# A change to a kernel

A Trainium2 kernel in raw Bass. Each change is traced through the code before it is run; then its result is given, and at the end why.

## The inputs

From the reference program:

~~~python
D_MODEL = 2048
BATCH = 1
SEQ = 256
DEPTH = 1
CHUNK = 64
D_MIX = D_MODEL
D_LRU = D_MIX // 2
D_POOL = D_MIX - D_LRU
LRU_HEADS = 16
LRU_HEAD_DIM = D_LRU // LRU_HEADS
CONV_WIDTH = 4
LRU_C = 8.0
POOL_WINDOWS = (2, 4, 8, 16)
POOL_GROUPS = len(POOL_WINDOWS)
POOL_GROUP_DIM = D_POOL // POOL_GROUPS
D_FF = ((8 * D_MODEL + 3 * 256 - 1) // (3 * 256)) * 256
N_MOD = 6
EPS = 1e-6
N_HEADS_MLA = 8
Q_LORA_RANK = 512
KV_LORA_RANK = 512
QK_NOPE_DIM = 128
QK_ROPE_DIM = 64
QK_HEAD_DIM = QK_NOPE_DIM + QK_ROPE_DIM
V_HEAD_DIM = 128
MLA_WIDTH = N_HEADS_MLA * V_HEAD_DIM
N_HEADS_SB = 8
SB_HEAD_DIM = 128
SB_WIDTH = N_HEADS_SB * SB_HEAD_DIM
D_FF_2 = -(-8 * D_MODEL // (3 * 256)) * 256
D_IN = Q_LORA_RANK + KV_LORA_RANK + QK_ROPE_DIM + 3 * SB_WIDTH + 2 * D_MODEL
Q_BLOCK = 128
ROPE_THETA = 10000.0
_drawn_inputs = setup_inputs
def setup_inputs(seed=0):
    out = dict(first_inputs(seed))
    for name, value in second_inputs(seed + 1).items():
        if name != "x":
            out[name + "_2"] = value
    return out
def setup_inputs(seed=0):
    import zlib
    import numpy as np
    out = dict(_drawn_inputs(seed))
    spreads = {}
    factors = {'g_norm_mix': 3.612,
     'b_conv': 4.468,
     'b_rg_a': 8.0,
     'b_rg_i': 8.0,
     'ls_pool': 2.705,
     'g_norm_ffn': 3.661,
     'g_norm1_2': 7.178,
     'g_norm2_2': 4.204,
     'g_q_latent_2': 8.0,
     'g_kv_latent_2': 8.0,
     'g_q_head_2': 8.0,
     'g_k_head_2': 8.0}
    for name, (base, spread) in spreads.items():
        noise = np.random.default_rng([zlib.crc32(name.encode()), seed]).standard_normal(out[name].shape)
        drawn = base * np.exp(spread * noise) if base else spread * noise
        out[name] = __import__('jax').numpy.asarray(drawn.astype(out[name].dtype))
    for name, factor in factors.items():
        out[name] = (out[name] * factor).astype(out[name].dtype)
    return out
~~~

## The kernel

This version passes the check below. Parts that the changes do not touch are left out, as marked.

~~~python
import numpy as np
from contextlib import ExitStack
import concourse.bass as bass
from concourse import mybir
F32 = mybir.dt.float32
F32R = mybir.dt.float32r
I32 = mybir.dt.int32
ALU = mybir.AluOpType
ACT = mybir.ActivationFunctionType
AX_X = mybir.AxisListType.X
T = 256
D = 2048
P = 128
KT = D // P
D_FF = 5632
# ... lines 16 to 18 left out
COLS = 512
ADA_COLS = 1024
NF = D_FF // COLS
# ... lines 22 to 33 left out
U_WIN1, U_WOUT1, U_FFN1, U_WIN2, U_KPE, U_GATES, U_LAT, U_PROJ, U_WOUT2, U_FFN2 = 0, 24, 40, 172, 204, 205, 237, 244, 260, 276
N_UNITS = 408
ND = NF - 1
A_FFN1, B_FFN1, C_FFN1 = 4 + 2 * ND, 4, 2 + 2 * ND
A_WIN2, B_WIN2 = A_FFN1 + 8, B_FFN1 + 8
LAT = [("A", 8), ("B", 12), ("C", 16), ("A", 0), ("B", 4), ("A", 20), ("B", 24)]
# ... lines 40 to 42 left out
MERGED = (2, 3, 0, 1)
Q_WIN1, Q_LAT, Q_PROJ_B, Q_PROJ_A, Q_WOUT2 = 0, 4, 6, 8, 10
NATIVE = ((0, 24), (2 * U_WOUT1, 2 * U_FFN1))
def native_before(s):
    return sum(max(0, min(s, last) - first) for first, last in NATIVE)
# ... lines 48 to 53 left out
    m = (at - ADA_OUT) % 12
    return m if m < 4 else 4 + m
def ada_uses(at):
    return sum(ada_slot(n) == ada_slot(at) for n in range(at))
def ada_last(at):
    return max(n for n in range(at) if ada_slot(n) == ada_slot(at))
W_OUT1 = [(0, 2), (0, 3), (1, 2), (1, 3), (2, 2), (2, 3), (0, 0), (0, 1), (1, 0), (1, 1), (2, 0), (2, 1),
          (3, 2), (3, 3), (3, 0), (3, 1)]
W_OUT1_PAIR = "BACB"
PIECES = [(0, 0), (1, 0), (0, 1), (1, 1), (2, 0), (2, 1), (3, 0), (3, 1)]
H_ORDER = (0, 2, 1, 3, 4, 5, 6, 7)
DOWN_LAST = [(0, 0), (0, 1), (1, 0), (1, 1), (0, 2), (1, 2), (0, 3), (1, 3)]
RING3 = ((2 * U_FFN1, 2 * U_WIN2 + 30), (2 * U_WOUT2 + 8, 2 * N_UNITS))
def ring(s):
    if s < 26:
        return s % 2, s
    for first, last in RING3:
        if first <= s < last:
            if s < first + 3:
                return (s - first) % 3, s - 47 if first == 2 * U_FFN1 else 2
            return (s - first) % 3, 3
    return s % 2, 2
class Count:
    def __init__(self):
        self.at, self.start, self.per, self.turn = 0, 0, 0, None
    def enter(self, turn, per):
        self.start, self.per, self.turn = self.at, per, turn
    def leave(self, turns):
        assert self.at - self.start == self.per, (self.at - self.start, self.per)
        self.at, self.per = self.start + self.per * turns, 0
    def value(self, more=0, times=1, over=1):
        n = (self.at + more) // over * times
        if not self.per:
            return n
        assert self.per % over == 0
        return self.turn * (self.per // over * times) + n
class Counts:
    def __init__(self):
        self.unit, self.sub = Count(), Count()
        self.A, self.B, self.C = Count(), Count(), Count()
        self.ada, self.ada_group = Count(), Count()
        self.gate, self.hid = Count(), Count()
        self.quad, self.chain = Count(), Count()
        self.all = dict(unit=self.unit, sub=self.sub, A=self.A, B=self.B, C=self.C, ada=self.ada,
                        ada_group=self.ada_group, gate=self.gate, hid=self.hid, quad=self.quad, chain=self.chain)
    def enter(self, turn, **per):
        for name, count in self.all.items():
            count.enter(turn, per.get(name, 0))
    def leave(self, turns):
        for count in self.all.values():
            count.leave(turns)
ADA_AFTER = {n: [first + k * (last - first) // 15 for k in range(KT)] for n, first, last in ((16, 1, 13), (24, 3, 18))}
ADA_REST = [(n, k) for n in range(4, 10) for k in range(KT)]
ADA_BEFORE = 12
ADA_IN_W_IN = {s: 2 if s > 10 else int(s in (7, 10)) for s in range(2, 24)}
ADA_FIRST = ADA_BEFORE + sum(ADA_IN_W_IN.values())
SUM_IN_W_OUT = {9: 6, 17: 7, 26: 8}
ROW_TURN_IN_W_OUT = 6
def build(nc, x, c_rows, positions, rows_src, weights, ada_w, base_const, att_const, rg_a, rg_i, w_pool, out):
    w_in, w_out, w_gate, w_up, w_down, w_in2, w_uq, w_ukv, w_pa, w_pb, w_out2, w_ffin2, w_ffout2 = weights
    with ExitStack() as ctx:
# ... lines 115 to 139 left out
        YF = place("YF", [P, KT, T])
        RAW = [place(f"RAW{i}", [P, 4, COLS]) for i in range(4)]
        WHI = [place(f"WHI{i}", [P, 2, COLS], F32R) for i in range(2)]
        WLO = [place(f"WLO{i}", [P, 2, COLS], F32R) for i in range(2)]
        WHI.append(WHI2)
        WLO.append(WLO2)
# ... lines 146 to 164 left out
        CON = tiles(64, 7)
        CS = [tiles(71, 1), tiles(72, 1)]
        PS = [ctx.enter_context(nc.psum_tensor(f"PS{i}", [P, 2, 512], F32)) for i in range(4)]
        PAIR = dict(A=PS[0], B=PS[1], C=PS[2], D=PS[3])
# ... lines 169 to 193 left out
        SUM8 = SM[:, 16:24]
        TINY = SM[:, 63:64]
        SUMS = SS.rearrange("p (g t n) -> p g t n", g=2, t=2)
        chunk = lambda t, n: t[:, :, n * 512:(n + 1) * 512]
        row = lambda t, n: t[:, n * 512:(n + 1) * 512].rearrange("p (a b) -> p a b", a=1).to_broadcast([P, 2, 512])
        KR = lambda hp, a: 28 + 2 * (hp % 2) + a
        gf_at = COL["g_norm_final"]
        gf_row = next(src for block_at, r, n, c0, c1, src in rows_src if (block_at * P + r, n) == (gf_at, KT))\
            .rearrange("(o r) n -> o (r n)", o=1)
        sem = lambda n: ctx.enter_context(nc.semaphore(n))
        raw_in = [sem(f"raw_in{i}") for i in range(4)]
        hi_done, lo_done, pe_sub = sem("hi_done"), sem("lo_done"), sem("pe_sub")
        pe_tb = sem("pe_tb")
        free = {p: sem(f"free_{p}") for p in "ABC"}
        ada_in = [sem(f"ada_in{i}") for i in range(16)]
        ada_op, ada_red, ada_bias = sem("ada_op"), sem("ada_red"), sem("ada_bias")
        yf_quad, h_hi, h_quad = sem("yf_quad"), sem("h_hi"), sem("h_quad")
        xhat, x_turned, xt_in, mc_done = sem("xhat"), sem("x_turned"), sem("xt_in"), sem("mc_done")
        ft_in, h_tb, x_half = sem("ft_in"), sem("h_tb"), sem("x_half")
        ft_two, h_two = sem("ft_two"), sem("h_two")
        act_chain, dve_chain, pool_chain = sem("act_chain"), sem("dve_chain"), sem("pool_chain")
        mix_w, base_in, c_in, con_in, pos_in, rows_in, x_rows = (
            sem(n) for n in ("mix_w", "base_in", "c_in", "con_in", "pos_in", "rows_in", "x_rows"))
        c_t, prm_t, prm_ready, praw_zero, cact = (
            sem(n) for n in ("c_t", "prm_t", "prm_ready", "praw_zero", "cact"))
        sq_ready, ms_ready, rt_ready = (sem(n) for n in ("sq_ready", "ms_ready", "rt_ready"))
        x_step, x_gained, gf_in = sem("x_step"), sem("x_gained"), sem("gf_in")
        row_mm, row_ev, row_out, gt_row = sem("row_mm"), sem("row_ev"), sem("row_out"), sem("gt_row")
        gate_done, up_done, hid_t, hid_hi, hid_lo = (
            sem(n) for n in ("gate_done", "up_done", "hid_t", "hid_hi", "hid_lo"))
        conv_step, lam_done, c8_done, rg_mm, rg_sig, a_done, tanh_done, gelu_done, m2_done, root_done = (
            sem(n) for n in ("conv_step", "lam_done", "c8_done", "rg_mm", "rg_sig", "a_done", "tanh_done",
                             "gelu_done", "m2_done", "root_done"))
        conv_first, ix_done = sem("conv_first"), sem("ix_done")
        bands, pooled_mm, pooled, pool_mm, pool_ev = (
            sem(n) for n in ("bands", "pooled_mm", "pooled", "pool_mm", "pool_ev"))
        lat_sq, lat_ss, lat_ms, lat_rt, lat_ev, ang_done, trig_done = (
            sem(n) for n in ("lat_sq", "lat_ss", "lat_ms", "lat_rt", "lat_ev", "ang_done", "trig_done"))
        lat_folded, hd_folded = sem("lat_folded"), sem("hd_folded")
        z_mm, z_dve, z_act, sp_done, u_mm, w_dve, a_act, y_mm, y_ev = (
            sem(n) for n in ("z_mm", "z_dve", "z_act", "sp_done", "u_mm", "w_dve", "a_act", "y_mm", "y_ev"))
        hd_sq, hd_ss, hd_ms, hd_rt, rope_in, rope_swap, hd_scaled = (
            sem(n) for n in ("hd_sq", "hd_ss", "hd_ms", "hd_rt", "rope_in", "rope_swap", "hd_scaled"))
        s_mm, s_dve, p_act, p_dve, pt_mm, pt_ev, o_mm, o_ev = (
            sem(n) for n in ("s_mm", "s_dve", "p_act", "p_dve", "pt_mm", "pt_ev", "o_mm", "o_ev"))
        s_out = sem("s_out")
        tiny_set = sem("tiny_set")
        m_turned = sem("m_turned")
        ctx.enter_context(nc.allow_non_contiguous_dma("column blocks of the weights"))
        block = ctx.enter_context(nc.Block())
        @block.sync
        def _(sp):
            c = Counts()
            def slot_free():
                last = 2 * (c.unit.at - 4)
                if any(first <= last < end for first, end in NATIVE):
                    sp.wait_ge(pe_sub, last + 2)
                elif last >= 0:
                    sp.wait_ge(lo_done, c.unit.value(-3, times=2) - native_before(last))
                c.unit.at += 1
                return (c.unit.at - 1) % 4
            def load(w, k, col):
                slot = slot_free()
                sp.dma_start(RAW[slot][:, :, :], w[:, bass.ds(k, 4), bass.ds(col, COLS)]).then_inc(raw_in[slot], 16)
            def group(w, col, kq=4):
                for q in range(kq):
                    load(w, 4 * q, col)
            def row_to_dram(k):
                sp.wait_ge(row_ev, k + 1)
                sp.dma_start(row_dram[k:k + 1, :].rearrange("o (r n) -> (o r) n", n=P), ROW16[:, :]).then_inc(row_out, 16)
            def row_from_dram(k, freed, value):
                sp.wait_ge(freed, value)
                sp.wait_ge(row_out, 16 * (k + 1))
                sp.dma_start(GT_ROW, row_dram[k:k + 1, :].to_broadcast([P, D])).then_inc(gt_row, 16)
            def ffn(k, wg, gcol, wu, ucol, wd):
                def gate_up(i):
                    group(wg, gcol + i * COLS)
                    group(wu, ucol + i * COLS)
                def down(i):
                    for n in range(4):
                        load(wd, i * 4, n * COLS)
                gate_up(0)
                gate_up(1)
                down(0)
                with sp.Fori(2, NF - 2) as i:
                    c.enter(i - 2, unit=12)
                    gate_up(i)
                    down(i - 1)
                c.leave(NF - 4)
                gate_up(NF - 2)
                row_to_dram(k)
                for n in range(4):
                    load(wd, (NF - 3) * 4, n * COLS)
                    if n == 0:
                        row_from_dram(k, x_step, 4 * k)
                gate_up(NF - 1)
                for f, n in DOWN_LAST:
                    load(wd, (NF - 2 + f) * 4, n * COLS)
            sp.dma_start(BASE[:, :], base_const).then_inc(base_in, 16)
            for n, source in enumerate(c_rows):
                sp.dma_start(CRAW[16 * n:16 * n + 16, :], source).then_inc(c_in, 16)
            for tb in range(2):
                sp.dma_start(X[:, tb, :], x[tb * P:(tb + 1) * P, :]).then_inc(x_rows, 16)
            sp.wait_ge(ada_op, 4)
# ... lines 298 to 314 left out
            with sp.Fori(0, 2) as i:
                c.enter(i, unit=8)
                group(w_in2, OFF + i * 1024)
                group(w_in2, OFF + 512 + i * 1024)
            c.leave(2)
            slot = slot_free()
            dst = RAW[slot][:, :, :].rearrange("p a (b n) -> p (a b) n", n=P)
            for half in (0, 64):
                sp.dma_start(dst[:, :, half:half + 64], w_in2[:, :, 1024:1088]).then_inc(raw_in[slot], 16)
            row_to_dram(2)
            with sp.Fori(3, 7) as i:
                c.enter(i - 3, unit=8)
                group(w_in2, OFF + i * 1024)
                group(w_in2, OFF + 512 + i * 1024)
            c.leave(4)
            def heads(w, per, at, n, first, count):
                slot = slot_free()
                for k in range(4):
                    sp.dma_start(RAW[slot][:, k, :].rearrange("p (h n) -> p h n", n=n),
                                 w[:, k, :].rearrange("p (h m) -> p h m", m=per)[:, first:first + count, at:at + n])\
                        .then_inc(raw_in[slot], 16)
# ... lines 336 to 342 left out
            with sp.Fori(0, 2) as i:
                c.enter(i, unit=4)
                group(w_pb, i * 2 * COLS, 2)
                group(w_pb, i * 2 * COLS + COLS, 2)
            c.leave(2)
# ... lines 348 to 355 left out
            assert c.unit.at == N_UNITS
            for n in range(4):
                for tb in range(2):
                    if n < 3 or tb:
                        sp.wait_ge(x_step, 12 + n + 1)
                    else:
                        sp.wait_ge(x_half, 4)
                    sp.dma_start(out[tb * P:(tb + 1) * P, n * 512:(n + 1) * 512], X[:, tb, n * 512:(n + 1) * 512])\
                        .then_inc(s_out, 16)
            sp.wait_ge(s_out, 8 * 16)
        EXTRA = {U_KPE: 1, **{U_LAT + n: 3 for n in range(7)}}
        def landed(eng, c):
            n = c.unit.at
            extra = sum(v for u, v in EXTRA.items() if u % 4 == n % 4 and u <= n)
            eng.wait_ge(raw_in[n % 4], c.unit.value(0, times=16, over=4) + 16 * (1 + extra))
        @block.gpsimd
        def _(pool):
            c = Counts()
            def ada(layer, col):
                for k in range(KT):
                    if layer == 0:
                        slot = ada_slot(c.ada.at)
                        if slot >= 8 and ada_uses(c.ada.at) == 0:
# ... lines 379 to 381 left out
                    else:
                        slot = c.ada.at % 4
                        pool.wait_ge(ada_op, c.ada.value(-3))
                    pool.dma_start(ADA[slot], ada_w[layer][:, k, bass.ds(col, ADA_COLS)])\
                        .then_inc(ada_in[slot], 16)
                    c.ada.at += 1
            def ada_quad(q):
                for k in range(KT):
                    slot = c.ada.at % 8
                    if c.ada.at >= 8:
                        pool.wait_ge(ada_op, c.ada.value(-7))
                    pool.dma_start(ADA[slot].rearrange("p (w n) -> p w n", w=2),
                                   ada_w[0][:, k, :].rearrange("p (w n) -> p w n", w=6)[:, 0:2, q * 512:(q + 1) * 512])\
                        .then_inc(ada_in[slot], 16)
                    c.ada.at += 1
            def step(ins):
                c.chain.at += 1
                ins.then_inc(pool_chain, 1)
                pool.wait_ge(pool_chain, c.chain.value())
# ... lines 401 to 403 left out
            for n, w in enumerate((rg_a, rg_i)):
                dst = tiles(48 + 4 * n, 4).rearrange("p (t j) -> p t j", j=P)
                for half in range(2):
                    pool.dma_start(dst[64 * half:64 * half + 64, :, 64 * half:64 * half + 64], w[half])\
# ... lines 408 to 411 left out
            pool.wait_ge(x_step, 4)
            pool.dma_start(GF_ROW, gf_row.to_broadcast([P, D])).then_inc(gf_in, 16)
            with pool.Fori(0, 10) as i:
                c.enter(i, ada=KT)
                ada(1, i * ADA_COLS)
            c.leave(10)
            pool.wait_ge(ada_op, c.ada.value())
            pool.dma_start(CON, att_const).then_inc(con_in, 16)
            pool.dma_start(tiles(73, 1).bitcast(I32), positions.to_broadcast([P, T])).then_inc(pos_in, 16)
            pool.wait_ge(free["B"], B_PROJ + 2)
            for g in (10, 11):
                ada(1, g * ADA_COLS)
        @block.scalar
        def _(act):
            c = Counts()
            def step(ins):
                c.chain.at += 1
                ins.then_inc(act_chain, 1)
                act.wait_ge(act_chain, c.chain.value())
            def hi(n=1):
                for _ in range(n):
                    half, slot = c.sub.at % 2, c.unit.at % 4
                    j, deep = ring(c.sub.at)
                    if half == 0:
# ... lines 436 to 438 left out
                    nc.scalar.activation(WHI[j][:, :, :], RAW[slot][:, 2 * half:2 * half + 2, :], ACT.Copy)\
                        .then_inc(hi_done, 1)
                    c.sub.at += 1
                    c.unit.at += half
            def copy_out(pair, dst, func=ACT.Copy):
                act.wait_ge(pe_sub, c.sub.value(-2))
                nc.scalar.activation(dst, flat(pair), func).then_inc(free[pair], 1)
# ... lines 446 to 453 left out
            squared = Count()
# ... lines 455 to 536 left out
            def win_body(tile, skip=0, before=ACT.Copy, func=ACT.Copy):
                at = lambda n: rf[:, bass.ds((tile + n) * T, 4 * T)]
                for s in range(skip, 16):
# ... lines 540 to 542 left out
                    if s == 9:
                        copy_out("A", at(0), func)
            def ffn(k, skip, final=False):
                def gate():
                    act.wait_ge(pe_sub, c.sub.value(-2))
                    if c.gate.at:
                        act.wait_ge(hid_t, c.gate.value())
                    nc.scalar.activation(G, flat("A"), ACT.Silu).then_inc(gate_done, 1)
                    c.gate.at += 1
                def hidden(dst=HID):
                    act.wait_ge(hid_t, c.hid.value(1))
                    nc.scalar.activation(dst[:, :, 0:T], four("B"), ACT.Copy).then_inc(hid_hi, 1)
                    c.hid.at += 1
# ... lines 556 to 616 left out
            def pooled_out(n):
                act.wait_ge(pooled_mm, n + 1)
                nc.scalar.activation(POOLED[n], four("C"), ACT.Copy).then_inc(pooled, 1)
# ... lines 620 to 627 left out
            nc.scalar.activation(tiles(0, 4), flat("A"), ACT.Copy).then_inc(free["A"], 1)
# ... lines 629 to 632 left out
            act.wait_ge(free["A"], 1)
# ... lines 634 to 636 left out
            for s in range(2, 24):
                hi()
                if s == 2:
                    nc.scalar.activation(tiles(16, 4), flat("C"), ACT.Copy).then_inc(free["C"], 1)
# ... lines 641 to 644 left out
                    copy_out("A", tiles(20, 4))
# ... lines 646 to 666 left out
            nc.scalar.activation(tiles(12, 4), flat("A"), ACT.Copy).then_inc(free["A"], 1)
            act.wait_ge(m2_done, 1)
            nc.scalar.activation(tiles(32, 8), tiles(48, 8), ACT.Sqrt, scale=-1.0).then_inc(root_done, 1)
            act.wait_ge(free["A"], 3)
# ... lines 671 to 694 left out
                    copy_out("A", tiles(24, 4))
# ... lines 696 to 702 left out
                    copy_out("A", tiles(0, 4))
# ... lines 704 to 713 left out
                    copy_out("A", tiles(16, 4))
# ... lines 715 to 724 left out
            for hp in range(4):
                for s in range(16):
                    hi()
                    if s == 1 and hp == 0:
                        act.wait_ge(pe_sub, c.sub.value(-2))
                        nc.scalar.activation(KPE, PAIR["C"][:, 0, 0:T], ACT.Copy).then_inc(free["C"], 1)
# ... lines 731 to 742 left out
                    if s == 9:
                        copy_out("A", tiles(8 * hp + 32, 4), ACT.Sigmoid)
# ... lines 745 to 751 left out
                    if s == 15:
                        act.wait_ge(y_mm, hp + 1)
                        nc.scalar.activation(yf[:, (8 + 2 * hp) * T:(10 + 2 * hp) * T], PAIR["C"][:, 0, :], ACT.Copy)\
# ... lines 755 to 777 left out
            for n in range(7):
# ... lines 779 to 786 left out
                if n == 3:
                    act.wait_ge(free["A"], A_LAT - 1)
                    act.wait_ge(free["C"], C_LAT)
# ... lines 790 to 796 left out
            act.wait_ge(free["A"], A_LAT)
# ... lines 798 to 842 left out
            ffn(3, 6)
            assert c.unit.at == N_UNITS
        @block.vector
        def _(dve):
            c = Counts()
            def step(ins):
                c.chain.at += 1
                ins.then_inc(dve_chain, 1)
                dve.wait_ge(dve_chain, c.chain.value())
            def lo(n=1):
                for _ in range(n):
                    half, slot = c.sub.at % 2, c.unit.at % 4
                    j, _ = ring(c.sub.at)
                    dve.wait_ge(hi_done, c.sub.value(1) - native_before(c.sub.at))
                    nc.vector.tensor_tensor(WLO[j][:, :, :], RAW[slot][:, 2 * half:2 * half + 2, :],
                                            WHI[j][:, :, :].bitcast(F32), ALU.subtract).then_inc(lo_done, 1)
                    c.sub.at += 1
                    c.unit.at += half
            def ada(kt, layer, acc=ACC):
                if layer == 0:
                    slot = ada_slot(c.ada.at)
                    dve.wait_ge(ada_in[slot], 16 * ada_uses(c.ada.at) + 16)
                else:
                    slot = c.ada.at % 4
                    dve.wait_ge(ada_in[slot], c.ada.value(4 * ada_uses(ADA_2) + 4 - ADA_2, times=16, over=4))
                scalar = CA[:, 16 * layer + kt:16 * layer + kt + 1]
                if kt == 0:
                    if c.ada_group.at:
                        dve.wait_ge(ada_red, c.ada_group.value())
                    ins = nc.vector.tensor_scalar(acc, ADA[slot], scalar, None, ALU.mult)
                else:
                    dve.wait_ge(ada_op, c.ada.value())
                    ins = nc.vector.scalar_tensor_tensor(acc, ADA[slot], scalar, acc, ALU.mult, ALU.add)
# ... lines 876 to 883 left out
            def ada_end():
                dve.wait_ge(ada_red, c.ada_group.value(1))
                if c.ada_group.at < 4:
                    q = c.ada_group.at
                    quad = lambda t: t[:, 0:32].rearrange("p (w n) -> p w n", w=2)[:, :, 4 * q:4 * q + 4]
                    nc.vector.tensor_tensor(quad(MOD), SMALL[:, 0:8].rearrange("p (w n) -> p w n", w=2), quad(PRM), ALU.add)\
                        .then_inc(ada_bias, 1)
                    c.ada_group.at += 1
                    return
                at = c.ada_group.value(0, times=8)
# ... lines 894 to 896 left out
                c.ada_group.at += 1
            def split(n_quads=4, src=YF, first=0):
                for q in range(first, first + n_quads):
                    c.quad.at += 1
                    dve.wait_ge(h_hi, c.quad.value())
                    nc.vector.tensor_tensor(H[:, 4 * q:4 * q + 4, T:2 * T], src[:, 4 * q:4 * q + 4, :],
                                            H[:, 4 * q:4 * q + 4, 0:T].bitcast(F32), ALU.subtract).then_inc(h_quad, 1)
            def split_merged(n):
                c.quad.at += 1
                dve.wait_ge(h_hi, c.quad.value())
                quad = slice(4 * MERGED[n], 4 * MERGED[n] + 4)
                nc.vector.tensor_tensor(H[:, quad, T:2 * T], four("D"), H[:, quad, 0:T].bitcast(F32), ALU.subtract)\
# ... lines 909 to 913 left out
            def modulation(gain, scale, groups, more=None):
# ... lines 915 to 917 left out
                if more is not None:
                    step(ins)
                    ins = nc.vector.tensor_tensor(MC[:, :], MC[:, :], PRM[:, more:more + 16], ALU.mult)
# ... lines 921 to 929 left out
            def split_affine(q):
                c.quad.at += 1
                dve.wait_ge(h_hi, c.quad.value())
                step(nc.vector.tensor_copy(H[:, 4 * q:4 * q + 4, 0:T], XT[q]))
                nc.vector.tensor_tensor(H[:, 4 * q:4 * q + 4, T:2 * T], XT[q],
                                        H[:, 4 * q:4 * q + 4, 0:T].bitcast(F32), ALU.subtract).then_inc(h_quad, 1)
# ... lines 936 to 965 left out
            def stats(k, tb, squares):
# ... lines 967 to 972 left out
                else:
                    step(nc.vector.tensor_reduce(TOTAL[:, tb:tb + 1], SS[:, 4 * tb:4 * tb + 4], AX_X, ALU.add))
                    ins = nc.vector.tensor_scalar(ms, TOTAL[:, tb:tb + 1].to_broadcast([P, 2]), EPS * D, None, ALU.add)
# ... lines 976 to 983 left out
            def h_piece(k, n, first=0, end=4):
                q, tb = PIECES[n]
                quad, cols = slice(4 * q + first, 4 * q + end), slice(tb * P, (tb + 1) * P)
# ... lines 987 to 990 left out
                step(nc.vector.tensor_copy(H[:, quad, cols], FT[n % 4][:, first:end, :]))
                nc.vector.tensor_tensor(H[:, quad, T + tb * P:T + (tb + 1) * P], FT[n % 4][:, first:end, :],
                                        H[:, quad, cols].bitcast(F32), ALU.subtract)\
# ... lines 994 to 1037 left out
            def ffn(k, a_free, c_free, skip, layers):
                def product(back=2):
                    dve.wait_ge(pe_sub, c.sub.value(-back))
                    dve.wait_ge(gate_done, c.hid.value(1))
                    nc.vector.tensor_tensor(G, flat("B"), G, ALU.mult).then_inc(up_done, 1)
                def hidden(dst=HID):
                    dve.wait_ge(hid_hi, c.hid.value(1))
# ... lines 1045 to 1088 left out
                with dve.Fori(3, NF - 2) as i:
                    beside = layers[1] is not None
# ... lines 1091 to 1094 left out
                for s in range(16):
# ... lines 1096 to 1100 left out
                    if s == 2:
                        dve.wait_ge(free["A"], freed[0] - 1)
                        dve.wait_ge(free["C"], freed[1] - 1)
# ... lines 1104 to 1216 left out
            def residual_of(n, last, freed):
                dve.wait_ge(pe_sub, 2 * U_WOUT1 + last + 1)
# ... lines 1219 to 1249 left out
            for s in range(16):
                lo()
                ada_beside(1, s, 16)
                if s == 6:
                    dve.wait_ge(lat_sq, 2)
                    half = YF[:, 0:8, :].rearrange("p (n h t) c -> p n h (t c)", n=2, h=2)
# ... lines 1256 to 1289 left out
            both = lambda at: CON[:, at:at + 384].rearrange("p (a b) -> p a b", a=1).to_broadcast([P, 2, 384])
            for hp in range(4):
                for s in range(16):
                    lo()
                    if s == 2:
                        dve.wait_ge(z_mm, hp + 1)
                        step(nc.vector.scalar_tensor_tensor(three(78), PAIR["C"][:, :, 0:384], 128 ** -0.5,
                                                            both(SB_ONE), ALU.mult, ALU.mult))
                        nc.vector.tensor_tensor(three(78), three(78), both(SB_NEG), ALU.add).then_inc(z_dve, 1)
# ... lines 1299 to 1308 left out
                    if s == 8 and hp == 1:
                        c.quad.at += 1
                        dve.wait_ge(h_hi, c.quad.value())
                        nc.vector.tensor_tensor(HQ[:, :, T:2 * T], R[:, 0:4, :], HQ[:, :, 0:T].bitcast(F32),
                                                ALU.subtract).then_inc(h_quad, 1)
# ... lines 1314 to 1319 left out
            def merge_b(g):
                dve.wait_ge(pe_sub, c.sub.value())
                nc.vector.tensor_tensor(tiles(48 + 4 * g, 4), flat("C"), tiles(48 + 4 * g, 4), ALU.mult)\
                    .then_inc(free["C"], 1)
# ... lines 1324 to 1374 left out
            for hp in range(4):
                dve.wait_ge(s_mm, hp + 1)
                step(nc.vector.scalar_tensor_tensor(SC, PAIR["A"][:, :, 0:384], 192 ** -0.5, both(MLA_NEG), ALU.mult,
# ... lines 1378 to 1408 left out
            def merge_a_gated(n):
                dve.wait_ge(pe_sub, 2 * U_PROJ + 16 + 4 * (n + 1))
                c.chain.at += 1
                nc.vector.tensor_tensor(ga(MERGED[n]), flat("AB"[n % 2]), ga(MERGED[n]), ALU.mult).then_inc(dve_chain, 1)
            def merge_a_added(n):
                pair, g = "AB"[n % 2], MERGED[n]
                dve.wait_ge(dve_chain, c.chain.value())
                dve.wait_ge(free["C"], C_PROJ)
# ... lines 1417 to 1443 left out
            modulation(COL["g_norm2_2"], mod_at(1, 4), 22)
            boundary("B", 3, B_PROJ + 2, 21)
            ffn(3, A_END, C_END, 6, (1, None))
            end = c.sub.value()
            for tb in range(2):
                last_half("C", 3, tb, C_END, end)
            assert c.unit.at == N_UNITS
        @block.tensor
        def _(pe):
            c = Counts()
            def mm(o, a, b, start, stop=False):
                return nc.tensor.matmul(o, a, b, start=start, stop=stop, skip_group_check=True)
            def sub(pair, src, k0, first, last, kind="W", counted=True):
                (j, _), used, o = ring(c.sub.at), c.all[pair], PAIR[pair]
                pe.wait_ge(lo_done, c.sub.value(1) - native_before(c.sub.at))
                if first and used.at:
                    pe.wait_ge(free[pair], used.value())
                for k in range(8 if kind == "K" else 0):
                    kk, n = k0 + k, slice(k % 4 * P, (k % 4 + 1) * P)
                    mm(o[:, 0, 0:T], WHI[j][:, k // 4, n], src[:, kk, 0:T], first and k == 0)
                    mm(o[:, 0, 0:T], WHI[j][:, k // 4, n], src[:, kk, T:2 * T], False)
                    ins = mm(o[:, 0, 0:T], WLO[j][:, k // 4, n], src[:, kk, 0:T], False, last and k == 7)
                for k in range(0 if kind == "K" else 2):
                    kk, begin, end = k0 + k, first and k == 0, last and k == 1
                    if kind == "W":
                        for t in range(4):
                            dst, n = o[:, t // 2, (t % 2) * T:(t % 2 + 1) * T], slice(t * P, (t + 1) * P)
                            mm(dst, WHI[j][:, k, n], src[:, kk, 0:T], begin and t % 2 == 0)
                            mm(dst, WHI[j][:, k, n], src[:, kk, T:2 * T], False)
                            ins = mm(dst, WLO[j][:, k, n], src[:, kk, 0:T], False, end)
                    if kind == "T":
                        for tb in range(2):
                            hi_x = src[:, kk, tb * P:(tb + 1) * P]
                            lo_x = src[:, kk, T + tb * P:T + (tb + 1) * P]
                            mm(o[:, tb, :], hi_x, WHI[j][:, k, :], begin)
                            mm(o[:, tb, :], lo_x, WHI[j][:, k, :], False)
                            ins = mm(o[:, tb, :], hi_x, WLO[j][:, k, :], False, end)
                ins.then_inc(pe_sub, 1)
                c.sub.at += 1
                used.at += last and counted
            def by_tokens(pair, src, k0, first, before=lambda tb: None, middle=lambda: None,
                          counted=True, second=lambda tb: None):
                used, o, js = c.all[pair], PAIR[pair], [ring(c.sub.at + i)[0] for i in range(2)]
                if first and used.at:
                    pe.wait_ge(free[pair], used.value())
                for tb in range(2):
                    before(tb)
                    for i in range(2):
                        if tb == 0:
                            if i == 1:
                                middle()
                            pe.wait_ge(lo_done, c.sub.value(i + 1) - native_before(c.sub.at))
                        if i == 1:
                            second(tb)
                        for k in range(2):
                            kk = k0 + 2 * i + k
                            hi_x = src[:, kk, tb * P:(tb + 1) * P]
                            lo_x = src[:, kk, T + tb * P:T + (tb + 1) * P]
                            mm(o[:, tb, :], hi_x, WHI[js[i]][:, k, :], first and i + k == 0)
                            mm(o[:, tb, :], lo_x, WHI[js[i]][:, k, :], False)
                            ins = mm(o[:, tb, :], hi_x, WLO[js[i]][:, k, :], False, not first and i + k == 2)
                        if tb == 1:
                            ins.then_inc(pe_sub, 1)
                    if tb == 0 and not first:
# ... lines 1508 to 1510 left out
            def group(pair, src=H, k0=0, units=4, kind="W", quads=None, ada_after=None, counted=True, then={},
                      order=range(4), turned=None, tail=False):
                begin = 0
                if turned is not None:
                    k, pairs = turned
                    base = 8 * (k - 1)
                    def before(tb):
                        if tb == 0:
                            pe.wait_ge(ada_bias, c.ada_group.value())
# ... lines 1520 to 1533 left out
                    begin = 2
                    then = {**then, 3: lambda: [turn(k, n, pairs) for n in (6, 7)]}
                for s in range(begin, 2 * units):
# ... lines 1537 to 1551 left out
            def ada_sum(acc=ACC):
                pe.wait_ge(ada_op, c.ada_group.value(1, times=KT))
                if c.ada_group.at:
                    pe.wait_ge(ada_bias, c.ada_group.value())
                for j in range(8):
                    ins = mm(SMALL[:, j:j + 1], acc[:, j * P:(j + 1) * P], ones[:, 0:1], True, True)
                ins.then_inc(ada_red, 1)
                c.ada_group.at += 1
            def ada_turn(acc=ACC):
                pe.wait_ge(ada_op, c.ada_group.value(1, times=KT))
                pe.wait_ge(ada_bias, c.ada_group.value())
# ... lines 1563 to 1565 left out
                c.ada_group.at += 1
            def turn_first():
                pe.wait_ge(ada_bias, c.ada_group.value())
# ... lines 1569 to 1578 left out
            def stay_warm(pair, n):
                for _ in range(n):
# ... lines 1581 to 1591 left out
            def row_turn(k, gate, groups):
# ... lines 1593 to 1595 left out
                nc.tensor.transpose(MISC[0:KT, 0:P], MOD[:, gate:gate + KT], ident).then_inc(row_mm, 1)
# ... lines 1597 to 1604 left out
            def raw_of(sub):
                unit = sub // 2
                pe.wait_ge(raw_in[unit % 4], 16 * (unit // 4) + 16)
                return RAW[unit % 4][:, sub % 2 * 2:sub % 2 * 2 + 2, :]
            def native(pair, src, quad, first, last, kind, then={}):
                used, o = c.all[pair], PAIR[pair]
                for s in range(2):
# ... lines 1612 to 1614 left out
                    for k in range(2):
                        t0, begin = 2 * s + k, first and s + k == 0
                        if kind == "W":
                            for t in range(4):
                                ins = mm(o[:, t // 2, (t % 2) * T:(t % 2 + 1) * T], w[:, k, t * P:(t + 1) * P],
                                         src[:, t0, :], begin and t % 2 == 0, last and s + k == 2)
                        else:
                            for tb in range(2):
                                ins = mm(o[:, tb, :], src[:, t0, tb * P:(tb + 1) * P], w[:, k, :], begin,
                                         last and s + k == 2)
# ... lines 1625 to 1628 left out
                used.at += last
            def native_by_tokens(pair, src, middle):
                w = [raw_of(c.sub.at + s) for s in range(2)]
                for tb in range(2):
                    for t0 in range(4):
                        ins = mm(PAIR[pair][:, tb, :], src[:, t0, tb * P:(tb + 1) * P], w[t0 // 2][:, t0 % 2, :], False,
# ... lines 1635 to 1642 left out
            def ffn(k, beside, gate_at):
                def hid_turn(more=1):
                    pe.wait_ge(up_done, c.hid.value(more))
# ... lines 1646 to 1650 left out
                def gate(then={}, **more):
                    group("A", kind="T", counted=False, then=then, **more)
                    c.gate.at += 1
                def up(**more):
                    if c.gate.at > 1:
                        pe.wait_ge(hid_lo, c.gate.value(-1))
                    group("B", kind="T", counted=False, **more)
                def down(ada_after=None, then=lambda n: {}):
                    pe.wait_ge(hid_lo, c.hid.value(1))
                    pe.wait_ge(gate_done, c.gate.value())
                    for n in range(4):
                        group("AC"[n % 2], kind="T", src=HID, units=1, ada_after=ada_after if n == 2 else None,
                              then=then(n))
                    c.hid.at += 1
                previous = {3: hid_turn}
                gate(turned=(k, "DC"))
                up()
                gate(previous)
                up()
                down(ada_after=0)
                gate(previous)
                up()
                down(ada_after=0)
                with pe.Fori(3, NF - 2) as i:
                    c.enter(i - 3, sub=24, A=2, C=2, hid=1, gate=1, ada_group=1 * beside)
                    gate(previous)
                    up()
                    down(ada_after=0 if beside else None)
                c.leave(NF - 5)
                gate({3: hid_turn, 5: lambda: row_turn(k, gate_at, c.ada_group.value())})
                up()
                row_read = lambda: pe.wait_ge(row_ev, k + 1)
                down(ada_after=0 if beside else None, then=lambda n: {1: row_read} if n == 1 else {})
                gate(previous)
                up()
                pe.wait_ge(gate_done, c.gate.value())
                for at, (f, n) in enumerate(DOWN_LAST):
                    if at in (0, 2):
                        pe.wait_ge(hid_lo, c.hid.value(1 + f))
# ... lines 1690 to 1697 left out
                c.hid.at += 2
# ... lines 1699 to 1709 left out
            for q in range(4):
                ada_sum((ACC, G)[q % 2])
                pe.wait_ge(h_hi, q + 1)
                for pair, kind in (("A", "W"), ("B", "W"), ("C", "T")):
                    native(pair, XT[q], q, q == 0, q == 3, kind)
            def gates(n):
# ... lines 1716 to 1718 left out
                if n == 0:
                    pe.wait_ge(pool_chain, 1)
                    pe.wait_ge(mix_w, 16 * 5)
                    pe.wait_ge(free["C"], 1)
                else:
                    pe.wait_ge(rg_sig, 4 * n)
                for t in range(n % 2 * 4, n % 2 * 4 + 4):
                    mm(flat("C")[:, t % 4 * T:(t % 4 + 1) * T], tiles(48 + 4 * kind, 4)[:, t * P:(t + 1) * P],
                       R[:, 24 + t, :], True, True).then_inc(rg_mm, 1)
            def windows(n):
# ... lines 1729 to 1731 left out
                else:
                    pe.wait_ge(free["A"], 2)
                    pe.wait_ge(pooled, 1)
                for t in range(4):
                    g, o, d = 2 * n + t // 2, four("C")[:, t, :], slice(t * P, (t + 1) * P)
                    mm(o[:, 0:144], XP[n][:, 0, d], LEFT[g], t % 2 == 0)
                    ins = mm(o[:, P:T], XP[n][:, 1, d], RIGHT[g], False, True)
                ins.then_inc(pooled_mm, 1)
            def pool_products(n):
# ... lines 1741 to 1744 left out
                for t in range(4):
                    g, oc = 2 * n + t // 2, t % 2
                    for kc in range(2):
                        ins = mm(four("C")[:, t, :], tiles(56 + 2 * g + kc, 1)[:, oc * P:(oc + 1) * P],
                                 POOLED[n][:, t // 2 * 2 + kc, :], kc == 0 and oc == 0, kc == 1)
                    ins.then_inc(pool_mm, 1)
            group("A", kind="T", quads=Q_WIN1, then={7: lambda: gates(0)})
            group("B", then={2: lambda: gates(1), 4: lambda: gates(2), 5: lambda: ada_turn((ACC, G)[0]),
                             6: lambda: gates(3)})
            group("A", then={0: lambda: windows(0), 2: lambda: windows(1), 4: lambda: pool_products(0),
# ... lines 1755 to 1772 left out
            group("A", kind="T", turned=(2, "DB"))
            group("B", kind="T", then={3: lambda: row_turn(2, mod_at(1, 2), 18)})
            for n in range(2):
                group("A", then={7: lambda: pe.wait_ge(row_ev, 3)} if n == 0 else {})
                group("B", ada_after=5)
            def latents_sum():
                pe.wait_ge(lat_folded, 1)
                mm(MISC, ones, YF[:, 0:5:4, :], True, True).then_inc(lat_ss, 1)
            group("A", then={6: latents_sum})
            group("B", ada_after=5, then={4: lambda: pe.wait_ge(lat_ms, 1)})
            sub("C", H, 0, True, False, "K")
            sub("C", H, 8, False, True, "K")
            heads_of = lambda hp: ((0, 2 * hp), (1, 2 * hp + 1))
            value = lambda tile, h, tb: rf[:, (tile + 4 * (h // 4)) * T + tb * 512 + h % 4 * P:][:, 0:P]
            def logits(hp):
                if hp == 0:
                    pe.wait_ge(con_in, 16)
                    pe.wait_ge(free["C"], C_FFN1 + 1)
                else:
                    pe.wait_ge(y_ev, hp)
                for a, h in heads_of(hp):
                    q, k = R[:, 8 + h, :], R[:, 16 + h, :]
                    mm(PAIR["C"][:, a, 0:256], k[:, 0:P], q, True, True)
                    ins = mm(PAIR["C"][:, a, 256:384], k[:, P:T], q[:, P:T], True, True)
                ins.then_inc(z_mm, 1)
            def tails(hp):
# ... lines 1799 to 1802 left out
                for a, h in heads_of(hp):
                    s, o = three(84)[:, a, :], PS[3][:, a, :]
                    mm(o[:, 0:256], CON[:, TRI:TRI + P], s[:, 0:256], True)
                    mm(o[:, 128:256], ones, s[:, 256:384], False, True)
                    ins = mm(o[:, 256:384], CON[:, TRI:TRI + P], s[:, 256:384], True, True)
                ins.then_inc(u_mm, 1)
            def weighted(hp):
                pe.wait_ge(a_act, hp + 1)
                for a, h in heads_of(hp):
                    w, o = three(81)[:, a, :], PAIR["C"][:, 0, a * T:(a + 1) * T]
                    mm(o, value(24, h, 0), w[:, 0:256], True)
# ... lines 1814 to 1818 left out
            def head_sums(hp):
                pe.wait_ge(hd_folded, hp + 1)
                if hp < 2:
                    pe.wait_ge(free["C"], C_LAT)
# ... lines 1823 to 1829 left out
            def swaps(hp):
                if hp == 0:
                    pe.wait_ge(rope_in, 1)
                    mm(SMALL[:, 0:T], CON[:, PERM:PERM + P], KPE, True, True).then_inc(rope_swap, 1)
                pe.wait_ge(rope_in, hp + 2)
                mm(SMALL[:, T:2 * T], CON[:, PERM:PERM + P], R[:, 16 + hp, :], True, True).then_inc(rope_swap, 1)
# ... lines 1836 to 1844 left out
            pe.wait_ge(free["A"], A_LAT)
# ... lines 1846 to 1896 left out
            pe.wait_ge(free["C"], C_PROJ)
# ... lines 1898 to 1947 left out
    one = np.ones((P, 3 * P), np.float32)
# ... lines 1949 to 1951 left out
    for at in (0, 2 * P):
# ... lines 1953 to 1961 left out
~~~

## The check

Each version is built for the chip and then run in the instruction-level simulator with its race detector on. The run must end, and the outputs must be finite and agree with the reference within bounds. A version can fail by a data race, a semaphore race, a deadlock, NaN or inf, wrong values, a read of memory that it has not written, or a refusal by the build. The simulator fills memory that was never written with NaN and refuses most reads of bytes that still belong to an earlier tile.

## Change 1, to the kernel above

~~~diff
--- before.py
+++ after.py
@@ -1468,8 +1468,8 @@
                     if kind == "W":
                         for t in range(4):
                             dst, n = o[:, t // 2, (t % 2) * T:(t % 2 + 1) * T], slice(t * P, (t + 1) * P)
-                            mm(dst, WHI[j][:, k, n], src[:, kk, 0:T], begin and t % 2 == 0)
-                            mm(dst, WHI[j][:, k, n], src[:, kk, T:2 * T], False)
+                            both = dst.rearrange("p (a b) -> p a b", a=1).to_broadcast([P, 2, T])
+                            mm(both, WHI[j][:, k, n], src[:, kk, :].rearrange("p (a b) -> p a b", a=2), begin and t % 2 == 0)
                             ins = mm(dst, WLO[j][:, k, n], src[:, kk, 0:T], False, end)
                     if kind == "T":
                         for tb in range(2):
~~~

### Trace

1. The single hunk is in `sub` of the tensor block, `kind == "W"`. Two matmuls per (k, t), both with stationary `WHI[j][:, k, n]`, one moving `src[:, kk, 0:T]` and one `src[:, kk, T:2 * T]`, become one. Its moving operand is `src[:, kk, :]` viewed as [P, 2, 256]. Its output is `dst` ([P, 256] of a PSUM bank) broadcast to [P, 2, 256]. The flag `begin and t % 2 == 0` moves to the merged matmul. The `WLO` matmul, semaphores and waits are unchanged.

2. Shapes. T = 256, so the moving operand has 2 × 256 = 512 columns. The Trainium skill's TensorE page puts the moving limit at 128×512, so the size is legal. `dst` is columns (t % 2)·256 to +256 of bank `t // 2` of the pair: 1 KiB inside one 2 KiB bank. The output never leaves that bank, so no bound is crossed.

3. Does `src[:, kk, :]` hold exactly 2T columns? `split` writes `H[:, quad, 0:T]` as the first part and `H[:, quad, T:2 * T]` as the remainder. `HQ` is written the same way at `0:T` and `T:2 * T`. The old matmuls read both halves, so the merged read covers the same bytes by the same writers, and `rearrange(..., a=2)` yields (hi, lo) in order. If a source were wider, the shapes would disagree; the allocation lines are left out, but nothing printed suggests extra columns. No unwritten read follows.

4. Ordering. `pe.wait_ge(lo_done, ...)` still precedes every matmul in the sub, and `pe.wait_ge(free[pair], used.value())` still guards the first one. `ins` is still the `WLO` matmul, and `ins.then_inc(pe_sub, 1)` still gives one increment per sub. Counts do not move, and no cross-engine access is added. That rules out a new race or deadlock from this hunk.

5. What does the repeated output do? The two blocks of 256 columns have an output step of 0 between them. Streamed column c and column 256 + c therefore both address `dst[:, c]`. The old pair gave WHI·hi + WHI·lo because the second instruction had start False and met set bits. Now one flag governs both visits.

6. First trip: `first` true, k = 0, so `begin` is True; t = 0. The merged matmul has start True. The Trainium skill's PSUM page says a first_mm matmul clears the zone's written bits and then overwrites its output data into the element while setting the bits; accumulation onto a set bit belongs to flag 0. Visit one puts WHI·hi into column c. Visit two, under the same flag, overwrites it with WHI·lo. The main product is lost, and `WLO`·hi is then added. What remains is two small correction terms.

7. Same trip, t = 1: start is False, and t = 0 left the bits of columns 256 to 511 clear in that bank. Visit one overwrites and sets the bit. By the flag-0 rule visit two adds, if visits are taken element by element. t = 2 starts the second bank and repeats step 6; t = 3 repeats t = 1.

8. Middle trip: k = 1, or any later sub: start False throughout, with bits set. Element by element, both visits add and the sum is right. An evaluation that gathers the old values and stores once per visit would keep only WHI·lo here too, which is worse. The last trip differs only in `end` on `WLO`, which is untouched.

9. Size of the loss. `begin` holds once per W group. A group of four units covers 4 × 4 = 16 contraction tiles, so tile k0 = 0 loses its leading product for output blocks t = 0 and t = 2. That is one sixteenth of the contraction in half of each group's output columns, roughly a quarter of the typical magnitude for random terms. The `W` groups feed printed projections such as `group("B", then=...)` of w_in and the w_in2 groups. Everything stays finite, as the wrong terms are ordinary products.

10. Could the build refuse first? A zero-step PSUM output respects the partition rule, since dim 0 steps one row, and 512 columns are within the limit. The Trainium skill does not say whether a repeated matmul output element is refused, so a refusal is possible but unsupported by the printed lines.

11. Weighing. The start-flagged merged matmul overwrites its own hi product at t = 0 and t = 2 on every schedule. This is certain under the stated flag rule, while a build refusal is only possible. The forecast is finite but wrong values.

Verdict before the run: it gives wrong values (chance of passing: 10 in 100).

### Result

The version was refused by the build.

~~~text
AssertionError: Matmult output 0 (PS1): the access pattern [[1024, 128], [0, 2], [1, 256]] ([step, count] pairs, steps in elements) names some elements more than once. No semaphore wait can go between two writes of one instruction, and bass does not define which of them stays (an accumulating DMA loses additions). Name each element once, or split the instruction into several, each waiting for the one before to complete.
  line 1752, in _: group("B", then={2: lambda: gates(1), 4: lambda: gates(2), 5: lambda: ada_turn((ACC, G)[0]),
  line 1547, in group: sub(pair, src, k0 + 4 * order[s // 2] + s % 2 * 2, s == 0, s == 2 * units - 1, kind, counted)
  line 1472, in sub: mm(both, WHI[j][:, k, n], src[:, kk, :].rearrange("p (a b) -> p a b", a=2), begin and t % 2 == 0)
  line 1455, in mm: return nc.tensor.matmul(o, a, b, start=start, stop=stop, skip_group_check=True)
~~~

## Why change 1 failed

Another version passed the same check. Against the failing version (the hunks that bear on the fault; 10 others are left out):

~~~diff
--- before.py
+++ after.py
@@ -1468,8 +1507,8 @@
                     if kind == "W":
                         for t in range(4):
                             dst, n = o[:, t // 2, (t % 2) * T:(t % 2 + 1) * T], slice(t * P, (t + 1) * P)
-                            both = dst.rearrange("p (a b) -> p a b", a=1).to_broadcast([P, 2, T])
-                            mm(both, WHI[j][:, k, n], src[:, kk, :].rearrange("p (a b) -> p a b", a=2), begin and t % 2 == 0)
+                            mm(dst, WHI[j][:, k, n], src[:, kk, 0:T], begin and t % 2 == 0)
+                            mm(dst, WHI[j][:, k, n], src[:, kk, T:2 * T], False)
                             ins = mm(dst, WLO[j][:, k, n], src[:, kk, 0:T], False, end)
                     if kind == "T":
                         for tb in range(2):
~~~

The merged call writes to `both = dst.rearrange("p (a b) -> p a b", a=1).to_broadcast([P, 2, T])`. One PSUM pair is [P, 2, 512], so a partition row is 1024 elements. `dst` is 256 adjacent columns of it, and the broadcast puts a step of 0 and a count of 2 in front. That gives the printed pattern `[[1024, 128], [0, 2], [1, 256]]`: 512 writes per partition onto 256 elements, each named twice.

The deciding rule comes from the message: an instruction's output may name each element once, because no semaphore wait can go between two writes of one instruction and bass does not define which write stays. The check runs as the call is traced, before any simulation. It stopped in `PS1`, pair B, at `group("B", then={2: lambda: gates(1), ...`, the first printed group with the default `kind="W"`. The `"A"` group printed just before it has `kind="T"` and never takes the changed lines. The message does not print `t`; it is likely the first, 0.

The repair's `W` hunk restores two matmuls, each with plain `dst` as output, the second with start False. Each names its 256 columns once, and the sum is formed across instructions. That cures the cause and does not merely quiet the check.

On a chip. The build refuses this version, so no program exists and nothing reaches a chip.

The trace in hindsight. Step 10 went wrong. It asked whether the build could refuse, saw the "zero-step PSUM output", checked only the partition step and the 512-column limit, and set refusal aside as "unsupported by the printed lines". The printed line with `to_broadcast([P, 2, T])` as an output was itself the evidence: two writes per element inside one instruction. The Trainium skill's DMA page gives the matching rule for DMA destinations, to name each element once; the message supplies it for a matmul output.

Step 6 assumed that the flag rules, which the PSUM page words per instruction, also hold between two visits inside one instruction; steps 7 and 8 made that a condition ("element by element") but still built on it. The lost hi product and the loss computed in step 9 were never run, and step 11's "This is certain under the stated flag rule" had no basis. Steps 2 to 5 recount correctly: 512 moving columns, one bank, both halves of `src` written, counts unchanged.

To carry over. When a change merges matmuls by broadcasting the output, write the output's [step, count] pairs out: a step of 0 with a count above 1 names elements twice, and this builder refuses that before any question of accumulated values arises.
